# A change to a kernel

A Trainium2 kernel in raw Bass. Each change is traced through the code before it is run; then its result is given, and at the end why.

## The inputs

From the reference program:

~~~python
D_MODEL = 1024
BATCH = 1
SEQ = 512
DEPTH = 1
GDN_HEADS = 4
GDN_HEAD_DIM = 128
GDN_WIDTH = GDN_HEADS * GDN_HEAD_DIM
CONV_WIDTH = 4
CHUNK = 64
SWA_HEADS = 8
SWA_HEAD_DIM = 64
SWA_WIDTH = SWA_HEADS * SWA_HEAD_DIM
DILATED_PATTERNS = ((128, 1), (512, 4), (2048, 16))
NUM_BUCKETS = 32
MAX_DISTANCE = 2048
MIX_WIDTH = GDN_WIDTH + SWA_WIDTH
IN_SIZES = (GDN_WIDTH, GDN_WIDTH, GDN_WIDTH, GDN_WIDTH, GDN_HEADS, GDN_HEADS,
            SWA_WIDTH, SWA_WIDTH, SWA_WIDTH)
IN_COLS = sum(IN_SIZES)
D_FF = ((-(-8 * D_MODEL // 3)) + 255) // 256 * 256
RMS_EPS = 1e-6
DEPTH_2 = 2
GRID_W = 64
CTX_LEN = 256
HEAD_DIM = 64
Q_BLOCK = 128
ROPE_THETA = 10000.0
EPS = 1e-6
MIX_HALF = D_MODEL // 2
NA_HEADS = MIX_HALF // HEAD_DIM
NA_WIN_R = 8
NA_WIN_C = 16
DA_VDIM = 2 * HEAD_DIM
DA_HEADS = MIX_HALF // DA_VDIM
GQA_Q_HEADS = MIX_HALF // HEAD_DIM
GQA_KV_HEADS = GQA_Q_HEADS // 4
HY_WIDTH = MIX_HALF
HY_EMB_DIM = 33
HY_FILTER_ORDER = 64
HY_FAST_DECAY = 0.3
def setup_inputs(seed=0):
    out = dict(first_inputs(seed))
    for name, value in second_inputs(seed + 1).items():
        if name != "x":
            out[name + "_2"] = value
    return out
def setup_inputs(seed=0):
    import zlib
    import numpy as np
    out = dict(_drawn_inputs(seed))
    spreads = {}
    factors = {'ffn_conv_b_2': 7.279,
     'na_q_gain_2': 8.0,
     'na_k_gain_2': 8.0,
     'na_rpb_2': 64.0,
     'da_q_gain_2': 8.0,
     'da_k_gain_2': 8.0,
     'da_lambda_q1_2': 6.789,
     'da_lambda_k1_2': 5.757,
     'da_lambda_q2_2': 8.0,
     'da_lambda_k2_2': 8.0,
     'da_subln_gain_2': 4.798,
     'gqa_q_gain_2': 8.0,
     'gqa_k_gain_2': 8.0,
     'hy_conv_b_2': 4.462,
     'hy_b2_2': 2.732,
     'hy_freq_2': 8.0}
    for name, (base, spread) in spreads.items():
        noise = np.random.default_rng([zlib.crc32(name.encode()), seed]).standard_normal(out[name].shape)
        drawn = base * np.exp(spread * noise) if base else spread * noise
        out[name] = jnp.asarray(drawn.astype(out[name].dtype))
    for name, factor in factors.items():
        out[name] = (out[name] * factor).astype(out[name].dtype)
    return out
~~~

## The kernel

This version passes the check below. Parts that the changes do not touch are left out, as marked.

~~~python
import concourse.bass as bass
import numpy as np
from concourse import mybir
from concourse.alu_op_type import AluOpType as ALU
from contextlib import ExitStack
F32 = mybir.dt.float32
R32 = mybir.dt.float32r
ACT = mybir.ActivationFunctionType
AX = mybir.AxisListType
P = 128
D = 1024
DT = D // P
S = 512
CTX = 256
T = S + CTX
F = 2816
FT = F // P
HALF = D // 2
HD = 64
# ... lines 20 to 24 left out
GRID_W = 64
WIN_R, WIN_C = 8, 16
# ... lines 27 to 38 left out
CHUNKS = ((0, 6), (6, 8), (14, 8))
# ... lines 40 to 79 left out
FIRST = {}
UNITS = 0
for _name, _n in STREAM:
    FIRST[_name] = UNITS
# ... lines 84 to 87 left out
class Serial:
    def __init__(self, eng, own):
        self.eng, self.own, self.n, self.at, self.per = eng, own, 0, None, 0
    def enter(self, at, per):
        self.at, self.per, self.begin = at, per, self.n
# ... lines 93 to 95 left out
        self.at = None
def link(e, ins):
    e.n += 1
    ins.then_inc(e.own, 1)
    e.eng.wait_ge(e.own, e.n if e.at is None else e.at * e.per + (e.n - e.per))
class Core:
    def __init__(self, nc, ctx, dram):
        self.nc, self.ctx, self.dram = nc, ctx, dram
        self.at = nc.sbuf_base + (-nc.sbuf_base) % 32
        self.x = self.place("x_res", DT * T).rearrange("p (t n) -> p t n", t=DT)
        h_at = self.at
        self.h_hi = self.place("act_hi", DT * T, R32).rearrange("p (t n) -> p t n", t=DT)
# ... lines 108 to 114 left out
        self.lo1 = self.over(big_at + 4 * 12288, "act_lo_first", DT * S, R32).rearrange("p (t n) -> p t n", t=DT)
# ... lines 116 to 130 left out
        self.at = levels_at + (-levels_at) % 32
        self.ada = self.over(ada_at, "ada_place", 5 * D).rearrange("p (s n) -> p s n", s=5)
# ... lines 133 to 139 left out
        self.ps = ctx.enter_context(nc.psum_tensor("ps", [P, 8 * 512], F32))
        self.sems = {}
        self.slot_landed = [self.sem(f"slot_landed_{i}") for i in range(SLOTS)]
        self.unit_done = self.sem("unit_done")
        self.hi_done = self.sem("hi_done")
        self.lo_done = self.sem("lo_done")
        self.half_used, self.half_hi, self.half_lo = self.sem("half_used"), self.sem("half_hi"), self.sem("half_lo")
        self.ada_rows, self.ada_rows_ready = self.sem("ada_rows"), self.sem("ada_rows_ready")
# ... lines 148 to 155 left out
    def over(self, at, name, cols, dtype=F32):
# ... lines 157 to 161 left out
    def sem(self, name):
        if name not in self.sems:
            self.sems[name] = self.ctx.enter_context(self.nc.semaphore(name))
        return self.sems[name]
    def bank(self, b, n=512, off=0):
        return self.ps[:, b * 512 + off:b * 512 + off + n]
# ... lines 168 to 175 left out
    def par(self, name, i=0, n=1):
        return self.params[:, COL[name][0] + i:COL[name][0] + i + n]
# ... lines 178 to 182 left out
    def slot_ready(self, eng, u, loop=None):
# ... lines 184 to 206 left out
def unit_products(k, pe, buf, u, hi, lo, blocks, widths, ready=None):
    slot = u % SPLITS
    for b in range(blocks):
        if ready is not None:
            pe.wait_ge(ready[0], ready[1] + b + 1)
        if u in HALVED and b in (0, blocks // 2):
            pe.wait_ge(*((k.half_lo, HALVED[u] + 1) if b == 0 else (k.lo_done, u + 1)))
        w = (k.w_hi[:, slot, b * P:(b + 1) * P], k.w_lo[:, slot, b * P:(b + 1) * P])
        col = 0
        for n in widths:
            last = products(pe, k.bank(2 * buf, n, col), w, (hi[:, b, col:col + n], lo[:, b, col:col + n]),
                            b == 0, b == blocks - 1)
            col += n
    last.then_inc(k.unit_done, 1)
def first_units(k, pe, name, hi, lo, widths, ready):
    u0 = FIRST[name]
    pe.wait_ge(k.lo_done, u0 + SPLITS)
    for b in range(DT):
        pe.wait_ge(ready[0], ready[1] + b + 1)
        for i in range(SPLITS):
# ... lines 227 to 235 left out
            if b == DT - 1:
                last.then_inc(k.unit_done, 1)
def dense_tensor(k, pe, name, tiles, hi, lo, widths, evac, ready=None, nbuf=4, behind=None):
    v0 = FIRST[name]
    for j in range(tiles):
# ... lines 241 to 244 left out
        if j >= nbuf:
            pe.wait_ge(evac, j - nbuf + 1)
        if v0 + j not in HALVED:
            pe.wait_ge(k.lo_done, v0 + j + 1)
# ... lines 249 to 259 stand in the diff
            w = (k.w_hi[:, slot, i * width:(i + 1) * width], k.w_lo[:, slot, i * width:(i + 1) * width])
# ... lines 261 to 267 stand in the diff
    return NORMS.index(name)
def keep_warm(k, pe, bank, times):
# ... lines 270 to 276 left out
def norm_square(k, s, name, t, src, n, sq=None):
# ... lines 278 to 285 left out
    s.eng.activation((k.sq if sq is None else sq)[:, buf, 0:n], src[:, t, 0:n], ACT.Square).then_inc(k.sem("norm_squares"), 1)
def norm_gather(k, v, name, t, n, sq=None):
    sq = k.sq if sq is None else sq
    v.eng.wait_ge(k.sem("norm_squares"), DT * norms_before(name) + t + 1)
    v.eng.tensor_tensor(sq[:, 0, 0:n], sq[:, 0, 0:n], sq[:, 1, 0:n], ALU.add).then_inc(k.sem("norm_gathered"), 1)
# ... lines 291 to 297 left out
        last = pe.matmul(k.bank(6, 1, b), sq[:, buf, b * P:(b + 1) * P], k.const("ones_d")[:, 0:1],
                         start=first and b == 0, stop=end, skip_group_check=True)
# ... lines 300 to 303 left out
        last = pe.matmul(k.ps[:, 2048 + b * P:2048 + (b + 1) * P], k.small[:, 104 + b:105 + b].broadcast_to([P, P]),
                         k.const("ident"), start=True, stop=True)
# ... lines 306 to 328 left out
def updated_scalar(k, s, name, before, n):
    for t in range(DT):
        s.eng.wait_ge(k.sem("x_updated"), before + t + 1)
# ... lines 332 to 337 left out
def norm_rstd(k, v, name, part):
    before = sum(2 if other.startswith("mod_") and other != "mod_f1" else 1 for other in NORMS[:norms_before(name)])
    v.eng.wait_ge(k.sem("norm_spread"), before + part + 1)
# ... lines 341 to 370 left out
def swap_halves(s, dst, src):
    for a in range(0, P, HD):
        for to, at in ((a, a + HD // 2), (a + HD // 2, a)):
            s.eng.copy(dst[to:to + HD // 2], src[at:at + HD // 2])
def swapped(k, i):
    return k.mix_flat[:, S * (i % 2):S * (i % 2 + 1)]
# ... lines 377 to 387 stand in the diff
        n, slots = tiles, [[] for _ in range(max(tiles + units, len(jobs)) + 3)]
        for i in range(1, n):
            slots[i].append(i - 1)
        for j in range(n - 1, len(jobs)):
            slots[n + (j - n + 1) // 2].append(j)
        self.slots = slots
    def tensor(self, pe, lo, ready=None):
        k, n = self.k, self.tiles
        for i, events in enumerate(self.slots):
            if i < n:
                u = FIRST[self.name] + i
                size = self.jobs[i][0].shape[-1]
                widths = (S, size - S) if size > S else (S,)
                if i < SPLITS and ready is not None:
# ... lines 402 to 416 stand in the diff
                pe.wait_ge(self.squares, self.b + j + 1)
                if j >= 1:
                    pe.wait_ge(self.rooted, self.b + j)
                last = pe.matmul(k.bank(6), mean, k.sq[:, j % 2, 0:S], start=True, stop=True)
                if size > S:
                    last = pe.matmul(k.bank(7, size - S), mean, k.sq[:, j % 2, S:size], start=True, stop=True)
                last.then_inc(self.summed, 1)
    def scalar(self, s):
        k, n = self.k, self.tiles
        def square(i):
            if i >= len(self.jobs):
# ... lines 428 to 445 stand in the diff
                split_ahead(k, s, FIRST[self.name] + i + 1 + SPLITS)
            elif i < n + self.units:
                split_ahead(k, s, FIRST[self.values] + i - n + 1 + SPLITS)
            if i <= n:
                square(i)
            for j in events:
                _, _, _, eps, factor, _ = self.jobs[j]
                size = self.jobs[j][0].shape[-1]
                s.eng.wait_ge(self.summed, self.b + j + 1)
                if j >= 2:
                    s.eng.wait_ge(self.normed, self.b + j - 1)
                s.eng.activation(k.probs[:, j % 2, 0:size], k.ps[:, 6 * 512:6 * 512 + size], ACT.Sqrt,
# ... lines 458 to 466 stand in the diff
            for j in events:
                x, _, gain, _, _, gain_swap = self.jobs[j]
                size = x.shape[-1]
                if gain_swap is not None:
                    v.eng.wait_ge(self.evac, self.e + j + 1)
                    rope_vector(k, v, x[:, 0:S], swapped(k, j), gain, gain_swap)
                v.eng.wait_ge(self.rooted, self.b + j + 1)
                if j < n:
                    v.eng.wait_ge(self.evac, self.e + j + 1)
                link(v, v.eng.reciprocal(k.rstd[:, 0:size], k.probs[:, j % 2, 0:size]))
                if gain_swap is None:
                    ins = v.eng.scalar_tensor_tensor(x, x, gain, k.rstd[:, 0:size], ALU.mult, ALU.mult)
                else:
                    v.eng.tensor_tensor(x[:, 0:S], x[:, 0:S], k.rstd[:, 0:S], ALU.mult)
# ... lines 481 to 489 stand in the diff
        self.sets = (k.pair_probs[0], k.pair_probs[1], third)
        self.scores, self.maxed, self.exps = k.sem("pair_scores"), k.sem("pair_maxed"), k.sem("pair_exps")
        self.inverted, self.scaled, self.mixed = k.sem("pair_inverted"), k.sem("pair_scaled"), k.sem("pair_mixed")
        self.turned, self.summed, self.stored = k.sem("pair_turned"), k.sem("pair_summed"), k.sem("pair_stored")
        self.parted = k.sem("pair_parted")
        self.copied = {"act": k.sem("pair_copied_act"), "dve": k.sem("pair_copied_dve")}
        self.first = before.last if before is not None else dict(pairs=0, parted=0, scaled=0, mixed=0, chunks=0, act=0, dve=0)
        self.joined = [sum(it["joined"] for it in pairs[:p]) for p in range(len(pairs))]
        self.wide = [sum(it["keys"].shape[-1] > S for it in pairs[:p]) for p in range(len(pairs) + 1)]
        count, N = dict(self.first), len(pairs)
        self.chunks, self.use, self.freed = {}, {}, []
        for p in range(N + 1):
            if p < N:
                it = pairs[p]
                total, self.chunks[p] = it["blocks"] * (1 if it["joined"] else 2), []
                for c, a in enumerate(range(0, total, 4)):
                    by = "dve" if c == 1 and not it["joined"] else "act"
                    count["chunks"], count[by] = count["chunks"] + 1, count[by] + 1
                    self.chunks[p].append((by, len(self.freed), a, min(a + 4, total), count["chunks"], count[by]))
                    self.freed.append((self.copied[by], count[by]))
            if p >= 1:
                self.use[p - 1] = len(self.freed)
                self.freed.append((self.stored, self.nth(p)))
        joined = sum(it["joined"] for it in pairs)
        self.last = dict(pairs=self.nth(N), parted=self.first["parted"] + self.wide[N], mixed=self.first["mixed"] + joined,
                         scaled=self.first["scaled"] + 2 * N - joined, chunks=count["chunks"], act=count["act"], dve=count["dve"])
# ... lines 516 to 524 left out
        at = 2 * T * (p % 2)
        return self.k.pair_turned[:, at + a * P:at + b * P]
    def small(self, p, first, h):
        at = first + 2 * (p % 2) + h
# ... lines 529 to 535 left out
        k, it = self.k, self.pairs[p]
# ... lines 537 to 553 left out
        k, it = self.k, self.pairs[p]
# ... lines 555 to 566 left out
        k, it, use = self.k, self.pairs[p], self.use[p]
# ... lines 568 to 571 left out
        for b, val in enumerate(it["values"]):
# ... lines 573 to 591 left out
    def scalar(self, s):
        k, N = self.k, len(self.pairs)
        def copy(p, first, end):
            for by, use, a, b, turned, _ in self.chunks[p][first:end]:
                if by == "act":
                    s.eng.wait_ge(self.turned, turned)
                    s.eng.copy(self.probs_turned(p, a, b), k.bank(self.turn_bank(use), (b - a) * P)).then_inc(self.copied[by], 1)
        def exp(p, h):
# ... lines 600 to 604 left out
            src, sign = (k.ps[:, at:at + n], 1.0) if it["bias"] is None else (self.probs(p, h), -1.0)
# ... lines 606 to 615 left out
    def vector(self, v, between=None):
        k, N = self.k, len(self.pairs)
        def invert(p, h):
            it = self.pairs[p]
            v.eng.wait_ge(self.exps, 2 * self.nth(p) + h + 1)
            if it["joined"] and h == 1:
                link(v, v.eng.reciprocal(self.small(p, 8, h), self.small(p, 4, h)))
                ins = v.eng.tensor_tensor(self.small(p, 8, h), self.small(p, 8, h), it["factor"], ALU.mult)
            else:
                ins = v.eng.reciprocal(self.small(p, 8, h), self.small(p, 4, h))
            ins.then_inc(self.inverted, 1)
# ... lines 627 to 668 left out
        for p, it in enumerate(self.pairs):
# ... lines 670 to 689 left out
def plain_norm_scalar(k, s, name, weight):
    norm_root(k, s, name, S)
    c0 = DT * LOWERED.index(name)
    for t in range(DT):
        s.eng.wait_ge(k.sem("norm_scaled"), c0 + t + 1)
        s.eng.copy(k.h_hi[:, t, 0:S], k.sq[:, t % 2, 0:S]).then_inc(k.sem("norm_hi"), 1)
    split_half(k, s, weight)
MIXES = ["mix1", "mix_e", "mix_o"]
def mix_split_scalar(k, s, name, n):
    for t in range(DT):
        s.eng.copy(k.h_hi[:, t, 0:n], k.mix[:, t, 0:n]).then_inc(k.sem("mix_hi"), 1)
# ... lines 701 to 706 left out
def post_norm_vector(k, v, name, m, gain):
    norm_invert(k, v, name, S)
    rstd = norm_rstd(k, v, name, 0)
    for t in range(DT):
        link(v, v.eng.scalar_tensor_tensor(m[:, t, 0:S], m[:, t, 0:S], k.par(gain, t), rstd,
                                          ALU.mult, ALU.mult))
        v.eng.tensor_tensor(k.x[:, t, 0:S], k.x[:, t, 0:S], m[:, t, 0:S], ALU.add).then_inc(k.sem("x_updated"), 1)
def residual_vector(k, v, name, layer, n, evac, norm):
    parts = ((0, S), (S, n)) if n > S else ((0, S),)
    for j in range(DT):
        if j >= 2:
            norm_gather(k, v, norm, j - 1, n)
        v.eng.wait_ge(k.unit_done, FIRST[name] + j + 1)
        for q, (a, b) in enumerate(parts):
# ... lines 721 to 723 left out
            if q == len(parts) - 1:
                ins.then_inc(evac, 1)
                v.eng.wait_ge(evac, j + 1)
            else:
                link(v, ins)
class Ffn:
    def __init__(self, k, name, layer, n, ada, norm, total=None):
        self.k, self.name, self.layer, self.n, self.total = k, name, layer, n, total
        self.parts = ((0, S), (S, n)) if n > S else ((0, S),)
        self.u0, self.ada, self.norm = FIRST[name], ada, norm
        self.lin, self.act, self.taps = k.sem("ffn_lin"), k.sem("ffn_act"), k.sem("ffn_taps")
        self.hidden, self.upper, self.ready = k.sem("ffn_hidden"), k.sem("ffn_upper"), k.sem("ffn_ready")
        self.added = k.sem("ffn_added")
        number = ["w_ffn1", "w_ffn2", "w_ffn3"].index(name)
        self.tiles, self.outs = FT * number, DT * len(CHUNKS) * number
        self.convolved = FT * (number - 1)
        if layer is not None:
# ... lines 741 to 753 stand in the diff
        if self.ada is None:
            return
# ... lines 756 to 762 stand in the diff
        if self.ada is None:
            return
        k, at = self.k, ADA * self.ada + n
        w = k.ada[:, 2 + n % 2, :]
        v.eng.wait_ge(k.ada_landed[n % 2], it * 16 + 16 * (at // 2 + 1))
        for q in range(2):
            ins = v.eng.scalar_tensor_tensor(k.ada[:, 4, :], w, 1.0, k.ada[:, q, :], ALU.mult, ALU.mult,
                                             accum_out=k.mod_flat[:, bass.ds(it * 4 + (2 * at + q), 1)])
            if q == 0:
                link(v, ins)
        ins.then_inc(k.ada_used, 1)
        v.eng.wait_ge(k.ada_used, it * 2 + (at + 1))
# ... lines 775 to 780 left out
        for scale in (8, 32):
# ... lines 782 to 785 left out
def ffn_tensor(f, pe, ready):
    k = f.k
    widths = tuple(b - a for a, b in f.parts)
    for c, (m0, nm) in enumerate(CHUNKS):
        off = f.off(c)
        def up(it, static):
            for s in range(4):
                if not static:
                    pe.wait_ge(f.hidden, it * 2 + (f.tiles + m0 + s // 2 - 1))
                elif c and s < 3:
                    pe.wait_ge(f.added, f.outs + DT * c - (1, 0, 2)[s])
                if static and c == 0 and s < SPLITS:
                    if s == 0:
                        first_units(k, pe, f.name, k.h_hi, k.lo3, widths, ready)
                    continue
                if static and f.u0 + off + s in HALVED:
                    unit_products(k, pe, s, f.u0 + off + s, k.h_hi, k.lo3, DT, widths)
                    continue
                pe.wait_ge(k.lo_done, it * 4 + (f.u0 + off + s + 1))
                unit_products(k, pe, s, f.u0 + off + s if static else (f.u0 + off + s) % SPLITS, k.h_hi, k.lo3, DT, widths)
# ... lines 806 to 808 left out
        for j in range(DT):
            if j < 3:
                pe.wait_ge(f.hidden, f.tiles + m0 + nm - 1 + j // 2)
# ... lines 812 to 818 left out
def ffn_scalar(f, s):
    k, n = f.k, f.n
    for c, (m0, nm) in enumerate(CHUNKS):
        u = f.u0 + f.off(c)
        def upper(it, j, half=False):
            s.eng.wait_ge(k.unit_done, it * 4 + (u + j + 1))
            k.slot_ready(s.eng, u + j + 2, (it, 4))
            rest = slice(HALF if half else 0, D)
            s.eng.copy(k.w_hi[:, (u + j) % SPLITS, rest], k.ring[:, (u + j + 2) % SLOTS, rest]).then_inc(k.hi_done, 1)
        def up(it, static):
            for a in range(2):
                m = it * 2 + (m0 + a)
                g = 2048 * a
                tmp = k.probs[:, a, 0:n]
# ... lines 833 to 840 stand in the diff
                    s.eng.activation(tmp, k.ps[:, g:g + n], ACT.Silu).then_inc(f.act, 1)
                else:
                    s.eng.activation(tmp, k.ps[:, g:g + n], ACT.Identity, bias=k.params[:, bass.ds(m + f.b, 1)],
                                     scale=k.params[:, bass.ds(m * 3 + (f.w + 1), 1)]).then_inc(f.lin, 1)
                    s.eng.wait_ge(f.taps, m + (f.convolved + 1))
                    s.eng.activation(tmp, tmp, ACT.Silu).then_inc(f.act, 1)
                if not begun:
# ... lines 848 to 854 stand in the diff
            f.ada_begin(s)
        up(0, True)
        with s.eng.Fori(1, nm // 2) as it:
            up(it, False)
        k.u_next = u + 2 * nm + SPLITS
        for j in range(DT):
            split_ahead(k, s, u + 2 * nm + j + 1 + SPLITS)
# ... lines 862 to 873 stand in the diff
                tmp = k.probs[:, a, :]
                if f.layer is not None:
                    v.eng.wait_ge(f.lin, m + (f.convolved + 1))
                    for q, (lo, hi) in enumerate(f.parts):
                        link(v, v.eng.scalar_tensor_tensor(tmp[:, lo + 1:hi], k.ps[:, g + lo:g + hi - 1],
                                                           k.params[:, bass.ds(m * 3 + f.w, 1)], tmp[:, lo + 1:hi],
                                                           ALU.mult, ALU.add))
                        ins = v.eng.scalar_tensor_tensor(tmp[:, lo:hi - 1], k.ps[:, g + lo + 1:g + hi],
                                                         k.params[:, bass.ds(m * 3 + (f.w + 2), 1)], tmp[:, lo:hi - 1],
                                                         ALU.mult, ALU.add)
                        if q == len(f.parts) - 1:
                            ins.then_inc(f.taps, 1)
                            v.eng.wait_ge(f.taps, m + (f.convolved + 1))
                        else:
                            link(v, ins)
                v.eng.wait_ge(k.unit_done, it * 4 + (u + 2 * a + 2))
                v.eng.wait_ge(f.act, m + (f.tiles + 1))
                v.eng.tensor_tensor(tmp[:, 0:n], tmp[:, 0:n], k.ps[:, val:val + n], ALU.mult).then_inc(f.hidden, 1)
                v.eng.wait_ge(f.upper, m + (f.tiles + 1))
# ... lines 893 to 908 stand in the diff
            if f.norm is not None and c == len(CHUNKS) - 1 and j >= 2:
                norm_gather(k, v, f.norm, j - 1, n, k.probs)
            v.eng.wait_ge(k.unit_done, u + 2 * nm + j + 1)
            if f.layer is None:
# ... lines 913 to 916 left out
            else:
                for q, (a, b) in enumerate(f.parts):
                    ins = v.eng.scalar_tensor_tensor(k.x[:, j, a:b], k.ps[:, buf + a:buf + b],
                                                     k.mod[:, f.layer, 40 + j, q:q + 1], k.x[:, j, a:b],
                                                     ALU.mult, ALU.add)
                    if q < len(f.parts) - 1:
# ... lines 923 to 929 stand in the diff
    b["qkvg"] = k.view(k.big, 0, 16, S)
    b["k_tok"] = k.view(k.big, 8192, 16, P)
# ... lines 932 to 947 left out
def dil_views(k):
    return (k.view(k.big, 0, 4, S), k.view(k.big, 2048, 4, S), k.view(k.big, 4096, 4, HALF),
            k.view(k.big, 6144, 8, S))
def pair(q, keys, values, out, bias=None, factor=None):
    return dict(q=q, keys=keys, values=values, blocks=len(values), out=out, bias=bias, factor=factor,
                joined=factor is not None)
def dil_pairs(k):
    q, key, val, bias = dil_views(k)
# ... lines 956 to 967 left out
def na_pairs(k):
    q, key, val = attn_views(k)
# ... lines 970 to 990 left out
def diff_pairs(k):
    q, key, val = attn_views(k)
# ... lines 993 to 1002 left out
def gqa_pairs(k):
    q, key, val = gqa_views(k)
    return [pair(q[:, t, i * P:(i + 1) * P], key[:, 0, 0:T], [val[:, b, :] for b in range(6)],
                 k.mix[:, t, i * P:(i + 1) * P]) for t in range(4) for i in range(4)]
def pair_stages(k):
    dil = PairAttention(k, dil_pairs(k), k.big[:, 10240:10240 + 2 * S])
    diff = PairAttention(k, diff_pairs(k), k.mix_flat[:, 0:2 * T], dil)
    na = PairAttention(k, na_pairs(k), k.h_flat[:, 0:2 * T], diff)
# ... lines 1011 to 1029 stand in the diff
    first_units(k, pe, "w_gqa", k.h_hi, k.lo2, (S, CTX), (k.sem("norm_lo"), DT * LOWERED.index("mod_a1")))
    def add(t):
        job = GQA + 1 + t
# ... lines 1033 to 1038 left out
    def spread_roots(t):
        pe.wait_ge(k.sem("gqa_inverted"), t + 1)
        if t >= 1:
            pe.wait_ge(normed, GQA + 1 + t)
        for b in range(PAIRS):
            for h in range(2):
                at, r = 32 + 8 * (t % 2) + 2 * b + h, slice(HD * h, HD * h + HD)
                last = pe.matmul(k.ps[r, 7 * 512 + b * P:7 * 512 + (b + 1) * P], k.small[:, at:at + 1].broadcast_to([P, HD]),
                                 k.const("ident"), start=True, stop=True)
        last.then_inc(k.sem("gqa_spread"), 1)
# ... lines 1049 to 1055 stand in the diff
        if t == 0:
            pe.wait_ge(squares, GQA + 1)
            pe.matmul(k.bank(6), k.const("heads64"), k.sq[:, 0, 0:S], start=True, stop=True)
            pe.matmul(k.bank(7, CTX), k.const("heads64"), k.sq[:, 0, S:T], start=True, stop=True).then_inc(summed, 1)
            pe.wait_ge(evac, 2)
# ... lines 1061 to 1071 left out
def gqa_project_scalar(k, s):
    q, key, val = gqa_views(k)
    u0, evac = FIRST["w_gqa"], k.sem("gqa_evac")
    squares, summed, rooted, normed = k.sem("head_squares"), k.sem("head_summed"), k.sem("head_rooted"), k.sem("head_normed")
    s.eng.wait_ge(k.unit_done, u0 + 1)
    split_ahead(k, s, u0 + 1 + SPLITS)
    s.eng.activation(k.sq[:, 0, 0:T], k.ps[:, 0:T], ACT.Square).then_inc(squares, 1)
    swap_halves(s, swapped(k, 0), k.bank(0))
    s.eng.copy(key[:, 0, :], k.ps[:, 0:T]).then_inc(evac, 1)
    split_ahead(k, s, u0 + 2 + SPLITS)
    s.eng.copy(k.probs[:, 1, 0:T], k.ps[:, 1024:1024 + T]).then_inc(evac, 1)
    def root(t):
        s.eng.wait_ge(summed, GQA + 2 + t)
        s.eng.activation(k.small[:, 16 + 8 * (t % 2):24 + 8 * (t % 2)], k.bank(6, 8), ACT.Sqrt, bias=k.par("eps_query"),
                         scale=float(HD)).then_inc(rooted, 1)
    for t in range(4):
        s.eng.wait_ge(k.unit_done, u0 + SPLITS + t + 1)
        split_ahead(k, s, u0 + 2 * SPLITS + t + 1)
        src = k.bank(gqa_bank(t))
# ... lines 1091 to 1106 stand in the diff
            link(s, s.eng.copy(val[:, 4:6, :], k.bank(1, CTX).rearrange("p (b n) -> p b n", b=2)))
    root(3)
def gqa_project_vector(k, v):
    q, key, _ = gqa_views(k)
    evac, rooted, normed = k.sem("gqa_evac"), k.sem("head_rooted"), k.sem("head_normed")
    v.eng.wait_ge(evac, 1)
    rope_vector(k, v, key[:, 0, 0:S], swapped(k, 0), k.par("gqa_k"), k.par("gqa_k_swap"))
    v.eng.wait_ge(rooted, GQA + 1)
    link(v, v.eng.reciprocal(k.rstd[:, 0:T], k.probs[:, 0, 0:T]))
# ... lines 1116 to 1129 stand in the diff
    b["x"] = k.view(k.big, 0, 12, S)
    b["w1"] = k.big[0:EMB, 6144:6144 + ORDER]
# ... lines 1132 to 1177 left out
def start_scalar(k, s):
    s.eng.wait_ge(k.loaded, 32)
# ... lines 1180 to 1189 stand in the diff
    pe.wait_ge(k.sem("dil_tables"), 48)
    hot, rel, logs = k.big[0:BUCKETS, 10240:10240 + LINE], k.big[0:BUCKETS, 10880:10888], k.big[0:1, 10888:10888 + LINE]
    for off, n, b in ((0, 512, 6), (512, LINE - 512, 7)):
        pe.matmul(k.ps[0:8, b * 512:b * 512 + n], rel, hot[:, off:off + n], start=True, stop=False)
        last = pe.matmul(k.ps[0:8, b * 512:b * 512 + n], k.consts[0:1, CCOL["ones"][0]:CCOL["ones"][0] + 8],
# ... lines 1195 to 1207 stand in the diff
    for j in range(8):
        s.eng.wait_ge(k.unit_done, FIRST["w_dil_qk"] + j + 1)
        split_ahead(k, s, FIRST["w_dil_qk"] + j + 1 + SPLITS)
        src = k.bank(2 * (j % 4))
        if j < 4:
            s.eng.activation(q[:, j, :].rearrange("p (b n) -> p b n", b=4)[:, :, ::-1], src.rearrange("p (b n) -> p b n", b=4),
                             ACT.Copy, scale=-HD ** -0.5).then_inc(evac, 1)
        else:
            s.eng.copy(key[:, j - 4, :], src).then_inc(evac, 1)
        s.eng.wait_ge(evac, j + 1)
# ... lines 1218 to 1223 stand in the diff
    for b in range(DT):
        w = slice(b * GATES, (b + 1) * GATES)
        last = products(pe, k.ps[0:GATES, 512:2 * 512], (k.w_hi[:, slot, w], k.w_lo[:, slot, w]),
                        (k.h_hi[:, b, 0:S], k.lo1[:, b, 0:S]), b == 0, b == DT - 1)
    last.then_inc(k.unit_done, 1)
# ... lines 1229 to 1236 left out
    dense_tensor(k, pe, "w_gdn", 16, k.h_hi, k.lo1, (S,), k.sem("gdn_taps"), behind=behind)
def gdn_project_scalar(k, s):
    x = gdn_views(k)["qkvg"]
    split_ahead(k, s, FIRST["w_gdn_gates"] + 1 + SPLITS)
    s.eng.wait_ge(k.unit_done, FIRST["w_gdn_gates"] + 1)
# ... lines 1242 to 1248 left out
    def root(j):
# ... lines 1250 to 1252 left out
        s.eng.activation(k.probs[:, j % 2, 0:S], k.bank(5 + 2 * (j % 2)), ACT.Sqrt, bias=k.par("eps_delta" if j < 4 else "eps"),
                         scale=float(P) if j < 4 else 1.0).then_inc(k.sem("head_rooted"), 1)
    for j in range(16):
        s.eng.wait_ge(k.unit_done, FIRST["w_gdn"] + j + 1)
        split_ahead(k, s, FIRST["w_gdn"] + j + 1 + SPLITS)
        gdn_gates_scalar(k, s, j)
        src = k.bank(2 * (j % 4))
        if j < 12:
            s.eng.activation(x[:, j, :], src, ACT.Copy, scale=k.par("conv_w", 4 * j + 3)).then_inc(k.sem("gdn_lin"), 1)
            s.eng.wait_ge(k.sem("gdn_lin"), j + 1)
        else:
            s.eng.activation(x[:, j, :], src, ACT.Silu).then_inc(k.sem("gdn_gate_left"), 1)
# ... lines 1265 to 1275 left out
        for back in (1, 2, 3):
# ... lines 1277 to 1298 left out
        link(s, s.eng.activation(soft, soft, ACT.Exp, scale=-1.0))
        s.eng.activation(soft, soft, ACT.Ln, bias=k.par("one")[DECAYS]).then_inc(k.sem("gates_exp"), 1)
# ... lines 1301 to 1331 left out
        for row, at, bank in ((y, DECAYS, 1), (beta, slice(0, GH), 3)):
# ... lines 1333 to 1343 left out
        for bank, tile, left in ((0, 8 + h, "masks_v_left"), (1, 4 + h, "masks_k_left")):
# ... lines 1345 to 1369 left out
        link(v, v.eng.tensor_tensor(m["at"][:, blk, :], m["at"][:, blk, :], chunk_mat(k, UPTO, 4), ALU.mult))
# ... lines 1371 to 1389 left out
        for dst, src in ((m["a"][:, blk, :], small_bank(k, base)), (m["at"][:, blk, :], small_bank(k, base + 1)),
                         (m["egc"][:, h, :], k.bank(base + 2))):
# ... lines 1392 to 1593 left out
def hy_project_scalar(k, s):
    x = hy_views(k)["x"]
    for j in range(12):
# ... lines 1597 to 1600 left out
        s.eng.activation(x[:, j, :], k.bank(2 * (j % 4)), ACT.Identity, bias=k.par("hy_conv_b", j),
                         scale=k.par("hy_conv_w", 3 * j + 1)).then_inc(k.sem("hy_lin"), 1)
# ... lines 1603 to 1637 left out
        for half, bank in enumerate((3, 5) if t % 2 == 0 else (7, 1)):
# ... lines 1639 to 1676 left out
def hy_transform_tensor(k, pe, f, cos_src, sin_src, bank):
    tables, col = hy_views(k)["tables"], slice(f * P, (f + 1) * P)
    for n in range(4):
        src = cos_src if n < 2 else sin_src
# ... lines 1681 to 1690 left out
        last = pe.matmul(k.bank(0, 1, c), k.sq[:, 1, c * P:(c + 1) * P], k.const("ones")[:, 0:1], start=True, stop=True)
# ... lines 1692 to 1720 left out
    for f, bank in enumerate((odd_banks, even_banks)):
# ... lines 1722 to 1732 left out
    for f, bank in enumerate((even_banks, odd_banks)):
# ... lines 1734 to 1752 left out
    for f, bank in enumerate((odd_banks, even_banks)):
# ... lines 1754 to 1757 left out
    for f, bank in enumerate((even_banks, odd_banks)):
# ... lines 1759 to 1781 left out
def sync_program(k, sp):
    d = k.dram
    for half, landed in enumerate(k.x_loaded):
        tiles = slice(half * DT // 2, (half + 1) * DT // 2)
# ... lines 1786 to 1791 left out
        def load(a, it=0):
# ... lines 1793 to 1826 left out
def gpsimd_program(k, pool):
    def lower(a, it=0):
# ... lines 1829 to 1839 left out
    def lower_units(first, end):
        for u in sorted(HALVED):
            if first <= u < end:
                lower_run(first, u)
                lower_halves(u)
                first = u + 1
# ... lines 1846 to 1856 left out
    for stage, values, units in (("dil", "w_dil_v", 4), ("diff", "w_diff_v", 4), ("na", "w_na_v", 4),
                                 ("gqa", "w_gqa", 6)):
# ... lines 1859 to 1876 left out
    for name, src, landed in (("w1", "hy_w1", "hy_net_loaded"), ("w2", "hy_w2", "hy_net_loaded"), ("w3", "hy_w3", "hy_net_loaded"),
                              ("feats", "feats", "hy_net_loaded"), ("w4", "hy_w4", "hy_tables"), ("decay", "decay", "hy_tables"),
                              ("tables", "dft", "hy_transforms")):
# ... lines 1880 to 2115 left out
def constants():
# ... lines 2117 to 2134 left out
    first = np.clip(cq - WIN_C // 2, 0, GRID_W - WIN_C)
# ... lines 2136 to 2140 left out
    which = np.arange(P) % (HD // 2)
# ... lines 2142 to 2154 left out
def hyena_tables():
# ... lines 2156 to 2167 left out
    back = np.stack([np.cos(angle), np.sin(angle)]).reshape(4, CTX, 2, P) / S
# ... lines 2169 to 2171 left out
def by_output(w, blocks=DT):
# ... lines 2173 to 2182 left out
def by_chunk(gate, up, down):
    first, out = alternate(gate, up), []
    for m0, nm in CHUNKS:
# ... lines 2186 to 2192 left out
def padded(a, first=0):
# ... lines 2194 to 2197 left out
def layout(i):
# ... lines 2199 to 2213 left out
    for l in range(2):
        up = g["w_up_2"][l]
# ... lines 2216 to 2225 left out
    order = [t + 4 * e for t in range(4) for e in range(2)]
# ... lines 2227 to 2266 left out
def kernel(**inputs):
# ... lines 2268 to 2275 left out
    dram["lines"] = nc.dram_tensor("bias_lines", (8, LINE), F32)
    dram["out"] = nc.dram_tensor("out_0", (P, DT, S), F32, kind="ExternalOutput").ap()
# ... lines 2278 to 2281 left out
~~~

## The check

Each version is built for the chip and then run in the instruction-level simulator with its race detector on. The run must end, and the outputs must be finite and agree with the reference within bounds. A version can fail by a data race, a semaphore race, a deadlock, NaN or inf, wrong values, a read of memory that it has not written, or a refusal by the build. The simulator fills memory that was never written with NaN and refuses most reads of bytes that still belong to an earlier tile.

## Change 1, to the kernel above

~~~diff
--- before.py
+++ after.py
@@ -249,11 +249,18 @@
         unit_products(k, pe, j % nbuf, v0 + j, hi, lo, DT, widths, ready if j == 0 else None)
         if behind is not None:
             behind(j)
-def values_unit(k, pe, name, lo, blocks, width, u):
+def values_unit(k, pe, name, lo, blocks, width, u, units, tiles=None):
     per = D // width
     slot = (FIRST[name] + u) % SPLITS
     pe.wait_ge(k.lo_done, FIRST[name] + u + 1)
-    for b in range(blocks):
+    order = range(blocks)
+    if tiles is not None:
+        evac, evacuated, n = tiles
+        holder = [max(i for i in range(n) if i % 3 == b // 2) for b in range(blocks)]
+        order = sorted(order, key=lambda b: holder[b])
+    for b in order:
+        if tiles is not None and u == 0:
+            pe.wait_ge(evac, evacuated + holder[b] + 1)
         for i in range(per):
             kt = u * per + i
             x = (k.h_hi[:, kt, b * P:(b + 1) * P], lo[:, kt, b * P:(b + 1) * P])
@@ -261,7 +268,19 @@
             pe.matmul(k.bank(b, width), x[0], w[0], start=kt == 0, stop=False, skip_group_check=True)
             pe.matmul(k.bank(b, width), x[0], w[1], start=False, stop=False, skip_group_check=True)
             last = pe.matmul(k.bank(b, width), x[1], w[0], start=False, stop=kt == DT - 1, skip_group_check=True)
-    last.then_inc(k.unit_done, 1)
+        if u == units - 1:
+            last.then_inc(k.sem("values_made"), 1)
+    pe.sem_inc(k.unit_done, 1)
+VALUES = {"w_dil_v": (0, 4, None), "w_diff_v": (4, 6, 8), "w_na_v": (10, 6, 8)}
+def values_out(k, e, name, dst, copy, first):
+    before, blocks, n = VALUES[name]
+    order = list(range(blocks))
+    if n is not None:
+        order.sort(key=lambda b: max(i for i in range(n) if i % 3 == b // 2))
+    for at in range(first, blocks, 2):
+        b = order[at]
+        e.eng.wait_ge(k.sem("values_made"), before + at + 1)
+        link(e, copy(dst[:, b, :], k.bank(b, HALF)))
 NORMS = ["norm1", "mix1_post", "norm2", "ffn1_post", "mod_a0", "mod_f0", "mod_a1", "mod_f1"]
 LOWERED = ["norm1", "norm2", "mod_a0", "mod_f0", "mod_a1", "mod_f1"]
 def norms_before(name):
@@ -377,11 +396,11 @@
 def rope_vector(k, v, x, xs, gain, gain_swap):
     link(v, v.eng.scalar_tensor_tensor(x, x, gain, k.const("cos", 0, S), ALU.mult, ALU.mult))
     link(v, v.eng.scalar_tensor_tensor(xs, xs, gain_swap, k.const("sin", 0, S), ALU.mult, ALU.mult))
-    link(v, v.eng.tensor_tensor(x, x, xs, ALU.add))
+    v.eng.tensor_tensor(x, x, xs, ALU.add).then_inc(k.sem("head_rotated"), 1)
 class Projection:
-    def __init__(self, k, name, tiles, values, units, width, dst, before, evacuated, turned, jobs):
+    def __init__(self, k, name, tiles, values, units, width, dst, before, evacuated, rotated, turned, jobs):
         self.k, self.name, self.tiles, self.values, self.units = k, name, tiles, values, units
-        self.width, self.dst, self.b, self.e, self.jobs = width, dst, before, evacuated, jobs
+        self.width, self.dst, self.b, self.e, self.r, self.jobs = width, dst, before, evacuated, rotated, jobs
         self.evac, self.backward = k.sem("head_evac"), turned
         self.squares, self.summed = k.sem("head_squares"), k.sem("head_summed")
         self.rooted, self.normed = k.sem("head_rooted"), k.sem("head_normed")
@@ -402,15 +421,13 @@
                     if i == 0:
                         first_units(k, pe, self.name, k.h_hi, lo, widths, ready)
                 else:
-                    if i >= 2:
-                        pe.wait_ge(self.evac, self.e + i - 1)
+                    if i >= 3:
+                        pe.wait_ge(self.evac, self.e + i - 2)
                     if u not in HALVED:
                         pe.wait_ge(k.lo_done, u + 1)
-                    unit_products(k, pe, i % 2, u, k.h_hi, lo, DT, widths)
+                    unit_products(k, pe, i % 3, u, k.h_hi, lo, DT, widths)
             elif i < n + self.units:
-                if i == n:
-                    pe.wait_ge(self.evac, self.e + n)
-                values_unit(k, pe, self.values, lo, T // P, self.width, i - n)
+                values_unit(k, pe, self.values, lo, T // P, self.width, i - n, self.units, (self.evac, self.e, n))
             for j in events:
                 x, mean = self.jobs[j][0:2]
                 size = x.shape[-1]
@@ -428,18 +445,23 @@
                 return
             x = self.jobs[i][0]
             size = x.shape[-1]
-            src = k.ps[:, 1024 * (i % 2):1024 * (i % 2) + size] if i < n else x
+            src = k.ps[:, 1024 * (i % 3):1024 * (i % 3) + size] if i < n else x
             if i >= 2:
                 s.eng.wait_ge(self.summed, self.b + i - 1)
             blocks = (lambda ap: ap.rearrange("p (b n) -> p b n", n=P)) if i < self.backward else (lambda ap: ap)
             back = (lambda ap: blocks(ap)[:, :, ::-1]) if i < self.backward else (lambda ap: ap)
             s.eng.activation(back(k.sq[:, i % 2, 0:size]), blocks(src), ACT.Square).then_inc(self.squares, 1)
-            if i < n:
-                if self.jobs[i][5] is not None:
-                    if i >= 2:
-                        s.eng.wait_ge(self.normed, self.b + i - 1)
-                    swap_halves(s, swapped(k, i), src[:, 0:S])
-                s.eng.copy(back(x), blocks(src)).then_inc(self.evac, 1)
+        def keep(i):
+            x = self.jobs[i][0]
+            size = x.shape[-1]
+            src = k.ps[:, 1024 * (i % 3):1024 * (i % 3) + size]
+            if self.jobs[i][5] is not None:
+                if i >= 2:
+                    s.eng.wait_ge(k.sem("head_rotated"), self.r + i - 1)
+                swap_halves(s, swapped(k, i), src[:, 0:S])
+            if i < self.backward:
+                x, src = x.rearrange("p (b n) -> p b n", n=P)[:, :, ::-1], src.rearrange("p (b n) -> p b n", n=P)
+            s.eng.copy(x, src).then_inc(self.evac, 1)
         for i, events in enumerate(self.slots):
             if i < n:
                 s.eng.wait_ge(k.unit_done, FIRST[self.name] + i + 1)
@@ -458,9 +480,9 @@
                                  bias=k.par(eps), scale=factor).then_inc(self.rooted, 1)
                 if j >= n - 1:
                     square(j + 2)
-        s.eng.wait_ge(k.unit_done, FIRST[self.values] + self.units)
-        for b in range(3, 6):
-            link(s, s.eng.copy(self.dst[:, b, :], k.bank(b, self.width)))
+            if i < n:
+                keep(i)
+        values_out(k, s, self.values, self.dst, s.eng.copy, 1)
     def vector(self, v):
         k, n = self.k, self.tiles
         for events in self.slots:
@@ -481,9 +503,7 @@
                     ins = v.eng.scalar_tensor_tensor(x[:, S:size], x[:, S:size], gain, k.rstd[:, S:size], ALU.mult, ALU.mult)
                 ins.then_inc(self.normed, 1)
                 v.eng.wait_ge(self.normed, self.b + j + 1)
-        v.eng.wait_ge(k.unit_done, FIRST[self.values] + self.units)
-        for b in range(3):
-            link(v, v.eng.tensor_copy(self.dst[:, b, :], k.bank(b, self.width)))
+        values_out(k, v, self.values, self.dst, v.eng.tensor_copy, 0)
 class PairAttention:
     def __init__(self, k, pairs, third, before=None):
         self.k, self.pairs = k, pairs
@@ -741,13 +761,18 @@
             self.w, self.b = COL[f"ffn_w{layer}"][0], COL[f"ffn_b{layer}"][0]
     def off(self, c):
         return 2 * CHUNKS[c][0] + DT * c
-    def step(self, c):
-        return CHUNKS[c][0] + DT * c
+    def step(self, c, a):
+        return CHUNKS[c][0] + DT * c + a + 2 if c else a - 1
+    def steps(self, c, j):
+        if c:
+            return [CHUNKS[c][0] + DT * c + CHUNKS[c][1] + j + 2]
+        n = CHUNKS[0][1] - 1 + j + min((j + 1) // 2, 3)
+        return [n, n + 1] if j in (0, 2, 4) else [n]
     def ada_load(self, s, n, it=0):
         if self.ada is None or n >= ADA:
             return
         k, at = self.k, ADA * self.ada + n
-        if at >= 2:
+        if at >= 2 or n < 2 and not isinstance(it, int):
             s.eng.wait_ge(k.ada_used, it * 2 + (at - 1))
         s.eng.dma_start(k.ada[:, 2 + n % 2, :], k.dram[f"w_ada{self.ada}"][it * 2 + n]).then_inc(k.ada_landed[n % 2], 16)
     def ada_begin(self, s):
@@ -756,7 +781,10 @@
         k = self.k
         s.eng.dma_start(k.ada[:, 0:2, :], bass.AP(k.dram["cond_rows"], 0, [[0, P], [D, 2], [1, D]])).then_inc(k.ada_rows, 16)
         self.ada_load(s, 0)
-        self.ada_load(s, 1)
+    def ada_rows(self, s):
+        if self.ada is None:
+            return
+        k = self.k
         s.eng.wait_ge(k.ada_rows, 16 * (self.ada + 1))
         s.eng.activation(k.ada[:, 0:2, :], k.ada[:, 0:2, :], ACT.Silu).then_inc(k.ada_rows_ready, 1)
     def ada_tile(self, v, n, it=0):
@@ -833,8 +861,6 @@
                 begun = static and c == 0 and a == 0
                 if not begun:
                     upper(it, 2 * a)
-                if static and c == 0 and a == 0:
-                    f.ada_load(s, 2)
                 if not (static and c == 0):
                     s.eng.wait_ge(f.ready, m + (f.tiles - 1))
                 if f.layer is None:
@@ -848,7 +874,10 @@
                     upper(it, 2 * a + 1)
                 s.eng.wait_ge(f.hidden, m + (f.tiles + 1))
                 s.eng.copy(k.hid_hi[:, it * 2 + a, 0:n], tmp).then_inc(f.upper, 1)
-                f.ada_load(s, f.step(c) + a + 3, it)
+                if begun:
+                    f.ada_rows(s)
+                else:
+                    f.ada_load(s, f.step(c, a) + 1, it)
         if c == 0:
             upper(0, 0, True)
             upper(0, 1)
@@ -862,12 +891,13 @@
             if f.norm is not None and c == len(CHUNKS) - 1:
                 s.eng.wait_ge(f.added, f.outs + DT * c + j + 1)
                 norm_square(k, s, f.norm, j, k.x if f.total is None else f.total, n, k.probs)
-            f.ada_load(s, f.step(c) + nm + j + 3)
+            for n in f.steps(c, j):
+                f.ada_load(s, n + 1)
 def ffn_vector(f, v):
     k, n = f.k, f.n
     for c, (m0, nm) in enumerate(CHUNKS):
         u = f.u0 + f.off(c)
-        def up(it):
+        def up(it, static):
             for a in range(2):
                 m = it * 2 + (m0 + a)
                 g, val = 2048 * a, 2048 * a + 1024
@@ -893,16 +923,17 @@
                 v.eng.tensor_tensor(k.hid_lo[:, it * 2 + a, 0:n], tmp[:, 0:n], k.hid_hi[:, it * 2 + a, 0:n].bitcast(F32),
                                     ALU.subtract).then_inc(f.ready, 1)
                 v.eng.wait_ge(f.ready, m + (f.tiles + 1))
-                f.ada_tile(v, f.step(c) + a + 2, it)
+                if static and c == 0:
+                    if a == 1 and f.ada is not None:
+                        v.eng.wait_ge(k.ada_rows_ready, f.ada + 1)
+                        f.ada_tile(v, 0)
+                else:
+                    f.ada_tile(v, f.step(c, a), it)
         per = (2 * (2 * len(f.parts) - 1) if f.layer is not None else 0) + (2 if f.ada is not None else 0)
-        if c == 0 and f.ada is not None:
-            v.eng.wait_ge(k.ada_rows_ready, f.ada + 1)
-            f.ada_tile(v, 0)
-            f.ada_tile(v, 1)
-        up(0)
+        up(0, True)
         with v.eng.Fori(1, nm // 2) as it:
             v.enter(it, per)
-            up(it)
+            up(it, False)
         v.leave(nm // 2 - 1)
         for j in range(DT):
             buf = 1024 * (j % 3)
@@ -923,7 +954,8 @@
                         link(v, ins)
             ins.then_inc(f.added, 1)
             v.eng.wait_ge(f.added, f.outs + DT * c + j + 1)
-            f.ada_tile(v, f.step(c) + nm + j + 2)
+            for n in f.steps(c, j):
+                f.ada_tile(v, n)
     f.ada_end(v)
 def gdn_views(k):
     b = {}
@@ -1011,19 +1043,20 @@
     return dict(dil=dil, diff=diff, na=na, gqa=PairAttention(k, gqa_pairs(k), k.big[:, 4608:4608 + 2 * T], na))
 def na_project(k):
     q, key, val = attn_views(k)
-    return Projection(k, "w_na_qk", 8, "w_na_v", 4, HALF, val, 16, 8, turned=4, jobs=
+    return Projection(k, "w_na_qk", 8, "w_na_v", 4, HALF, val, 16, 8, 8, turned=4, jobs=
                       [(q[:, t, :], k.const("heads64"), k.par("na_q_down"), "eps_query", float(HD), None) for t in range(4)]
                       + [(key[:, t, :], k.const("heads64"), k.par("na_k"), "eps", 1.0, None) for t in range(4)]
                       + [(k.mix[:, 4 + t, :], k.const("heads128"), k.par("subln"), "eps_subln", SUBLN, None)
                          for t in range(4)])
 def diff_project(k):
     q, key, val = attn_views(k)
-    return Projection(k, "w_diff_qk", 8, "w_diff_v", 4, HALF, val, 8, 0, turned=0, jobs=
+    return Projection(k, "w_diff_qk", 8, "w_diff_v", 4, HALF, val, 8, 0, 0, turned=0, jobs=
                       [(q[:, t, :], k.const("heads64"), k.par("da_q"), "eps_query", float(HD), k.par("da_q_swap")) for t in range(4)]
                       + [(key[:, t, :], k.const("heads64"), k.par("da_k"), "eps", 1.0, k.par("da_k_swap")) for t in range(4)])
 GQA = 28
+GQA_ROTATED = 8
 def gqa_bank(t):
-    return 4 if t % 2 == 0 else 0
+    return (4, 0, 2, 4)[t]
 def gqa_project_tensor(k, pe):
     v0, evac = FIRST["w_gqa"], k.sem("gqa_evac")
     squares, summed, rooted, normed = k.sem("head_squares"), k.sem("head_summed"), k.sem("head_rooted"), k.sem("head_normed")
@@ -1049,7 +1082,7 @@
     for t in range(4):
         u = v0 + SPLITS + t
         if t >= 1:
-            pe.wait_ge(evac, (1, 3, 4)[t - 1])
+            pe.wait_ge(evac, (1, 2, 3)[t - 1])
         if u not in HALVED:
             pe.wait_ge(k.lo_done, u + 1)
         unit_products(k, pe, gqa_bank(t) // 2, u, k.h_hi, k.lo2, DT, (S,))
@@ -1091,16 +1124,16 @@
         if t >= 1:
             s.eng.wait_ge(summed, GQA + t)
         s.eng.activation(k.sq[:, (t + 1) % 2, 0:S], src, ACT.Square).then_inc(squares, 1)
-        if t >= 1:
-            s.eng.wait_ge(normed, GQA + t)
-        swap_halves(s, swapped(k, t + 1), src)
-        s.eng.copy(q[:, t, 0:S], src).then_inc(evac, 1)
         if t == 0:
             s.eng.wait_ge(summed, GQA + 1)
             s.eng.activation(k.probs[:, 0, 0:T], k.ps[:, 6 * 512:6 * 512 + T], ACT.Sqrt, bias=k.par("eps"))\
                 .then_inc(rooted, 1)
         else:
             root(t - 1)
+        if t >= 1:
+            s.eng.wait_ge(k.sem("head_rotated"), GQA_ROTATED + t)
+        swap_halves(s, swapped(k, t + 1), src)
+        s.eng.copy(q[:, t, 0:S], src).then_inc(evac, 1)
         if t == 1:
             s.eng.wait_ge(k.sem("gqa_turned"), 1)
             link(s, s.eng.copy(val[:, 0:4, :], k.bank(5).rearrange("p (b n) -> p b n", b=4)))
@@ -1116,14 +1149,24 @@
     v.eng.tensor_tensor(key[:, 0, 0:S], key[:, 0, 0:S], k.rstd[:, 0:S], ALU.mult)
     v.eng.scalar_tensor_tensor(key[:, 0, S:T], key[:, 0, S:T], k.par("gqa_k"), k.rstd[:, S:T], ALU.mult, ALU.mult)\
         .then_inc(normed, 1)
-    for t in range(4):
-        v.eng.wait_ge(evac, 3 + t)
-        rope_vector(k, v, q[:, t, 0:S], swapped(k, t + 1), k.par("gqa_q"), k.par("gqa_q_swap"))
+    def invert(t):
         v.eng.wait_ge(rooted, GQA + 2 + t)
         v.eng.reciprocal(k.small[:, 32 + 8 * (t % 2):40 + 8 * (t % 2)], k.small[:, 16 + 8 * (t % 2):24 + 8 * (t % 2)])\
             .then_inc(k.sem("gqa_inverted"), 1)
+    def rotate(t):
+        v.eng.wait_ge(evac, 3 + t)
+        rope_vector(k, v, q[:, t, 0:S], swapped(k, t + 1), k.par("gqa_q"), k.par("gqa_q_swap"))
+    def scale(t):
         v.eng.wait_ge(k.sem("gqa_spread"), t + 1)
+        v.eng.wait_ge(k.sem("head_rotated"), GQA_ROTATED + 2 + t)
         v.eng.tensor_tensor(q[:, t, 0:S], q[:, t, 0:S], k.bank(7), ALU.mult).then_inc(normed, 1)
+    rotate(0)
+    for t in range(1, 4):
+        invert(t - 1)
+        rotate(t)
+        scale(t - 1)
+    invert(3)
+    scale(3)
     v.eng.wait_ge(normed, GQA + 5)
 def hy_views(k):
     b = {}
@@ -1180,10 +1223,6 @@
     s.eng.wait_ge(k.sem("lam_sums"), 1)
     s.eng.activation(k.small[:, 114:116], k.bank(7, 2), ACT.Exp).then_inc(k.sem("lam_exps"), 1)
     s.eng.wait_ge(k.sem("lam_exps"), 1)
-def values_vector(k, v, name, units, dst, width, blocks):
-    v.eng.wait_ge(k.unit_done, FIRST[name] + units)
-    for b in range(blocks):
-        link(v, v.eng.tensor_copy(dst[:, b, :], k.bank(b, width)))
 def dil_project_tensor(k, pe):
     dense_tensor(k, pe, "w_dil_qk", 8, k.h_hi, k.lo1, (S,), k.sem("dil_project_evac"), (k.sem("norm_lo"), 0))
     pe.wait_ge(k.sem("dil_project_evac"), 8)
@@ -1195,13 +1234,13 @@
                          logs[:, off:off + n], start=False, stop=True)
     last.then_inc(k.sem("dil_lines"), 1)
     for u in range(4):
-        values_unit(k, pe, "w_dil_v", k.lo1, 4, HALF, u)
+        values_unit(k, pe, "w_dil_v", k.lo1, 4, HALF, u, 4)
 def dil_project_vector(k, v):
     v.eng.wait_ge(k.sem("dil_lines"), 1)
     v.eng.tensor_scalar(k.big[0:8, 11528:11528 + LINE], k.ps[0:8, 6 * 512:6 * 512 + LINE], -1.0, None, ALU.mult)\
         .then_inc(k.sem("dil_lines_kept"), 1)
     v.eng.wait_ge(k.sem("dil_lines_kept"), 1)
-    values_vector(k, v, "w_dil_v", 4, dil_views(k)[2], HALF, 4)
+    values_out(k, v, "w_dil_v", dil_views(k)[2], v.eng.tensor_copy, 0)
 def dil_project_scalar(k, s):
     q, key, _, _ = dil_views(k)
     evac = k.sem("dil_project_evac")
@@ -1218,6 +1257,7 @@
     s.eng.wait_ge(k.sem("dil_lines_kept"), 1)
     s.eng.dma_start(k.dram["lines"].ap(), k.big[0:8, 11528:11528 + LINE]).then_inc(k.sem("dil_lines_out"), 16)
     split_ahead(k, s, FIRST["w_dil_v"] + 4 + SPLITS)
+    values_out(k, s, "w_dil_v", dil_views(k)[2], s.eng.copy, 1)
 def gdn_project_tensor(k, pe):
     slot = FIRST["w_gdn_gates"] % SPLITS
     pe.wait_ge(k.lo_done, FIRST["w_gdn_gates"] + 1)
~~~

### Trace

1. Hunks in order.
 - `values_unit`: per-bank order, evac waits, `values_made`, and `pe.sem_inc(k.unit_done, 1)`. `values_out` is new and reads banks 0-5.
 - `rope_vector` and `Projection`: `head_rotated`, three PSUM buffers (banks 0-5), and `keep(i)` after the Sqrt. The value copies are divided between scalar and vector.
 - `Ffn`: `step(c, a)`, `steps(c, j)`, `ada_load`, `ada_rows`. `ffn_scalar` and `ffn_vector` gain `for n in f.steps(c, j)`.
 - GQA: banks (4, 0, 2, 4), evac waits (1, 2, 3), root before the copy, and split invert/rotate/scale.
 - dil: `values_out` on both engines.

2. Value banks. With n=8, buffer 0 is last held by i=6, buffer 1 by i=7, buffer 2 by i=5. So `holder` for b=0..5 is 6,6,7,7,5,5 and the order is 4,5,0,1,2,3. The waits are evac e+6, e+6, e+7, e+7, e+8, e+8. Each bank is written after its `keep` copy. Vector reads banks 4,0,2 on `values_made` 1,3,5; scalar reads 5,1,3 on 2,4,6. The bases 0, 4, 10 match 4+6+6 blocks. No bank is shared with the matmul in flight.

3. `pe.sem_inc(k.unit_done, 1)`: does it announce completion? The Trainium skill's PSUM page says that an increment on a sequencer-only instruction may fire while a matmul is in flight, and that completion needs the increment on the matmul or on a drain. `upper` shows the weight rule: `unit_done` at u+j+1, then overwrite slot (u+j) % SPLITS. If `split_ahead` does the same, w_hi could be overwritten early. Its body is left out, as is the way `sem_inc` is issued, so this remains a possible data race. The value readers use `values_made`, which sits on matmuls.

4. Can two increments of `unit_done` swap? Before value unit 0, PE has waited for evac e+8 (dil: evac 8), which follows completion of the last projection unit. The later value increments are all sequencer ones. No swap appears.

5. Projection trips. i=0,1,2 use buffers 0,1,2; i=3 waits evac e+1, i=7 waits e+5. Scalar at i=2: square(2), Sqrt of job 1, wait `head_rotated` r+1 (job 0), swap into half 0, copy. Vector job 0 needs only evac e+1, so no cycle forms. At i=7 the wait is r+6, job 5's rotation, whose evac e+6 is older. The x read after the rope comes behind `link(reciprocal)`, whose wait orders it on the FIFO vector queue. Bank 4 at i=2 of the diff stage is behind `norm_lo` for all eight tiles; for na the preceding guard is left out.

6. GQA. t=1 writes bank 0 after evac 1, t=2 bank 2 after evac 2, t=3 bank 4 after evac 3 (q tile 0). Each wait names the bank's reader. `head_rotated` starts at 8 from diff; the key makes 9, q tile t makes 10+t, and `scale(t)` waits 10+t. Scalar t=3 waits 11, tile 1. root(2) rewrites small[16:24], which invert(0) reads; ordering depends on PE's left-out position of `add(2)` behind `spread_roots(0)`.

7. Ada numbering. The static part of chunk 0 does tile 0; loop it=1 does 1,2 and it=2 does 3,4. `steps(0, j)` gives 5,6 / 7 / 8,9 / 10 / 11,12 / 13 / 14 / 15. Chunk 1 starts at 6+8+0+2=16 and its down part ends at 6+8+8+7+2=31; chunk 2 starts at 32 and ends at 14+16+8+7+2=47. Tile 1 in the loop has at=-1: slot 1, landed 16+16*0=16, used wait 2. Its column is 4-2=2. The counts close.

8. Ada loads. Load 2 comes at it=1, a=0, with `ada_used` at 2-1=1, so slot 0 is free after tile 0. Load 7 at j=0 waits for 6, tile 5, which vector performs first at j=0. The link formula `at * per + (e.n - per)` does not depend on how many links the static part made. Nothing blocks.

9. What does the name `n` hold after the new loop? `ffn_scalar` begins `k, n = f.k, f.n`, and `up` is nested and uses `k.probs[:, a, 0:n]`, `k.ps[:, g:g + n]`, `k.hid_hi[:, it * 2 + a, 0:n]`. The down loop now runs `for n in f.steps(c, j)` in the same function scope. `ffn_vector` does the same with its `k, n = f.k, f.n`. Nothing printed restores n, and `steps` always returns something, even when `ada` is None.

10. By hand for `w_ffn1`, size 512. Chunk 0 up runs with n=512. After its down j=0, n=6; after j=7, n=15. Chunk 1's `up` reads the rebound variable: Silu, product, hid_hi and hid_lo cover only columns 0:15. PE still uses `widths` from `f.parts`, 512 columns, so columns 15:512 of hid_hi/hid_lo in reused slots are chunk 0's. After chunk 1, n=31. The hidden values, and therefore x, are wrong with certainty. For slots 6 and 7, first filled in chunk 1, the unwritten columns may hold bytes of whatever occupied that place earlier; the allocation is left out.

11. The norm that follows. In chunk 2, j=0 calls `norm_square(..., n, k.probs)` with n=31; later j use n=40 up to 46. The rest of `k.probs[:, buf, ...]` keeps chunk 0's `tmp`, the product silu(gate)*value, which is signed. The norm matmul reads `sq[:, buf, b * P:(b + 1) * P]` blocks against `ones_d`, so the sums for the later columns are sums of signed stale numbers, not of squares. With hundreds of such columns, negative sums far past 1e-6 are expected. The root (its lines left out, an ACT Sqrt elsewhere) then takes a negative argument and gives NaN. `post_norm_vector` multiplies by that rstd and adds to x.

12. Does the shrinking cause an ordering fault? All waits and increments remain, and accesses only get smaller. The semaphores do not change.

13. Weighing. The rebound `n` in both FFN functions is certain on every schedule, and its most probable first sign is NaN from the root over signed stale columns; merely finite wrong values are the weaker alternative. The sequencer increment of `unit_done` is earlier in the program and could be reported as a data race, but rests on unprinted lines. The forecast is failure by NaN.

Verdict before the run: it produces NaN or inf (chance of passing: 4 in 100).

### Result

The version failed with a data race.

~~~text
RaceCondition: Single-core race (core 0)
WRITE(w_hi_61) without proper synchronization with prior op READ(w_hi_61) which is PE instruction #233, but this WRITE is only synchronized with PE instructions through #212.
Prior Instruction I-1293 :  PE Matmult out=[dt.float32@ps_set+1536:[[4096, 128], [1, 512]]] in=[dt.float32r@w_hi_61_set:[[2048, 128], [1, 512]], dt.float32r@act_lo_first_55_set+384:[[4096, 128], [1, 128]]] start_tensor_calc=False stop_tensor_calc=False tile_size=(128, 128) tile_position=(0, 0) 
Current Instruction I-13253 : ACT TensorCopy wait:S[unit_done]>=9 out=[dt.float32r@w_hi_61_set:[[2048, 128], [1, 1024]]] in=[dt.float32@ring_60_set+2048:[[4096, 128], [1, 1024]]]  update:S[hi_done]++1
~~~

## Trying a fix

Step 3 found it: I-13253 waits `unit_done>=9`, incremented by the sequencer before matmul I-1293 (PE #233; PE is covered only through #212). The final matmul must raise `unit_done`; the last block's reader waits on that count. Step 9's rebound `n` is renamed as well.

~~~diff
--- before.py
+++ after.py
@@ -269,8 +269,8 @@
             pe.matmul(k.bank(b, width), x[0], w[1], start=False, stop=False, skip_group_check=True)
             last = pe.matmul(k.bank(b, width), x[1], w[0], start=False, stop=kt == DT - 1, skip_group_check=True)
-        if u == units - 1:
+        if u == units - 1 and b != order[-1]:
             last.then_inc(k.sem("values_made"), 1)
-    pe.sem_inc(k.unit_done, 1)
-VALUES = {"w_dil_v": (0, 4, None), "w_diff_v": (4, 6, 8), "w_na_v": (10, 6, 8)}
+    last.then_inc(k.unit_done, 1)
+VALUES = {"w_dil_v": (0, 4, None), "w_diff_v": (3, 6, 8), "w_na_v": (8, 6, 8)}
 def values_out(k, e, name, dst, copy, first):
     before, blocks, n = VALUES[name]
@@ -280,5 +280,8 @@
     for at in range(first, blocks, 2):
         b = order[at]
-        e.eng.wait_ge(k.sem("values_made"), before + at + 1)
+        if at == blocks - 1:
+            e.eng.wait_ge(k.unit_done, FIRST[name] + 4)
+        else:
+            e.eng.wait_ge(k.sem("values_made"), before + at + 1)
         link(e, copy(dst[:, b, :], k.bank(b, HALF)))
 NORMS = ["norm1", "mix1_post", "norm2", "ffn1_post", "mod_a0", "mod_f0", "mod_a1", "mod_f1"]
@@ -892,6 +895,6 @@
                 s.eng.wait_ge(f.added, f.outs + DT * c + j + 1)
                 norm_square(k, s, f.norm, j, k.x if f.total is None else f.total, n, k.probs)
-            for n in f.steps(c, j):
-                f.ada_load(s, n + 1)
+            for num in f.steps(c, j):
+                f.ada_load(s, num + 1)
 def ffn_vector(f, v):
     k, n = f.k, f.n
@@ -955,6 +958,6 @@
             ins.then_inc(f.added, 1)
             v.eng.wait_ge(f.added, f.outs + DT * c + j + 1)
-            for n in f.steps(c, j):
-                f.ada_tile(v, n)
+            for num in f.steps(c, j):
+                f.ada_tile(v, num)
     f.ada_end(v)
 def gdn_views(k):
~~~

Each value unit now raises `unit_done` from its final matmul, so the weight slot is free when counted. `values_made` gains 3, 5 and 5, which the bases 0, 3 and 8 match; the last block waits for four units. Both FFN functions keep their width. The risk lies in left-out lines: the next PSUM users behind the divided value copies, and GQA's `root(2)` against `invert(0)`. A pass is somewhat more likely than not. Chance of passing: 60 in 100.

The patched version passed the check.

The pass confirms the completion fix, which cures the fault; value order and divided copies stay. The patched version was not run on a chip, and no run tested the `num` renames alone. Two phrases need correcting. "before matmul I-1293": `pe.sem_inc` follows it in program order and could only fire before it completed. "must raise `unit_done`": the queue could instead wait for its last matmul before the `sem_inc`.

## Why change 1 failed

The deciding rule is on the Trainium skill's PSUM page: a bare sequencer-only increment, with no drain or wait for completion before it, is not a completion signal, since it may fire while matmuls are in flight. Before the change, `last.then_inc(k.unit_done, 1)` sat on the unit's last matmul, and matmuls complete in program order. With the bare increment a chip can overwrite weights that are still being read.

The trace in hindsight. Step 3 quoted the right line and the right rule, then left it as "a possible data race" because the body of `split_ahead` is left out, and step 13 ranked it below NaN. The printed code pointed to the race: the removed `last.then_inc(k.unit_done, 1)` was the unit's only completion signal, `upper` waits for `unit_done` and then refills slot `(u + j) % SPLITS`, and `split_ahead(k, s, FIRST["w_dil_v"] + 4 + SPLITS)` keeps the same lookahead.

Step 4 tested only the order of increments, never whether matmuls had finished. It also misplaced a wait: in `Projection` the wait for evac e+8 comes inside value unit 0, before blocks 2 and 3, not before the unit, though still ahead of its `sem_inc`.

Steps 9 and 10 hold: `for n in f.steps(c, j)` rebinds the width that `up` reads. The patched version uses `num` instead. No run shows what the rebinding alone would give, so the NaN of step 11 is unproved; the race in the earlier dil stage came first.

To carry over. When a change moves a semaphore increment from an engine instruction, such as the last matmul, onto a separate sequencer instruction, list every read or reuse of a buffer that waits on that semaphore. Treat the engine instructions before the increment as unfinished, unless the queue drains or waits for their own completion first.
